# PEER expert stage: half of the replicated token rows moved to PSUM, bank ring cut to four, V-row ring lengthened to nine

A Trainium2 kernel in raw Bass, reviewed for correctness before it was run.

## The reference

~~~python
import math
import jax
import jax.numpy as jnp
from jax import lax
import numpy as np
D_MODEL = 1024
BATCH = 1
SEQ = 256
DEPTH = 1
DEC_BATCH = 8
DEC_SEQ = 4
PAST_LEN = 1024
PAGE_SIZE = 128
MLA_HEADS = 8
MLA_NOPE = 64
MLA_ROPE = 32
MLA_V = 64
Q_LORA = 384
KV_LORA = 256
MLA_SCALE = (MLA_NOPE + MLA_ROPE) ** -0.5
DSA_HEADS = 8
DSA_KV_HEADS = 2
DSA_HEAD_DIM = 64
DSA_SCALE = DSA_HEAD_DIM ** -0.5
IDX_HEADS = 8
IDX_DIM = 64
IDX_ROPE = 32
IDX_TOPK_MAX = 256
IDX_W_SCALE = (IDX_HEADS * IDX_DIM) ** -0.5
REL_BUCKETS = 32
REL_MAX_DIST = 128
PEER_HEADS = 8
PEER_NKEYS = 128
PEER_EXPERTS = PEER_NKEYS * PEER_NKEYS
PEER_QDIM = 256
PEER_HALF = PEER_QDIM // 2
PEER_TOPK = 16
PEER_CHUNK = 256
ROPE_THETA = 10000.0
NORM_EPS = 1e-6
Q_BLOCK = 128
SPLITS = (Q_LORA, KV_LORA, MLA_ROPE, DSA_HEADS * DSA_HEAD_DIM, DSA_KV_HEADS * DSA_HEAD_DIM,
          DSA_KV_HEADS * DSA_HEAD_DIM, IDX_HEADS * IDX_DIM, IDX_DIM, IDX_HEADS)
D_IN = sum(SPLITS)
MIX_WIDTH = MLA_HEADS * MLA_V + DSA_HEADS * DSA_HEAD_DIM
kernel_name = 'hybrid_mla_dsa_peer_step'
def rmsnorm(x, g):
    xf = x.astype(jnp.float32)
    y = xf * lax.rsqrt(jnp.mean(xf * xf, axis=-1, keepdims=True) + NORM_EPS)
    return y.astype(x.dtype) * g
def rope(x, pos):
    half = x.shape[-1] // 2
    inv = ROPE_THETA ** (-jnp.arange(half, dtype=jnp.float32) / half)
    ang = pos.astype(jnp.float32)[:, None, None] * inv
    cos, sin = jnp.cos(ang), jnp.sin(ang)
    xf = x.astype(jnp.float32)
    x1, x2 = xf[..., :half], xf[..., half:]
    return jnp.concatenate([x1 * cos - x2 * sin, x2 * cos + x1 * sin], axis=-1).astype(x.dtype)
def rel_bucket(dist):
    max_exact = REL_BUCKETS // 2
    n = jnp.maximum(dist, 0)
    nf = jnp.maximum(n, 1).astype(jnp.float32)
    large = max_exact + (jnp.log(nf / max_exact) / math.log(REL_MAX_DIST / max_exact)
                         * (REL_BUCKETS - max_exact)).astype(jnp.int32)
    large = jnp.minimum(large, REL_BUCKETS - 1)
    return jnp.where(n < max_exact, n, large)
def to_blocks(a):
    b, s = a.shape[:2]
    return a.reshape((b, s // Q_BLOCK, Q_BLOCK) + a.shape[2:]).swapaxes(0, 1)
def from_blocks(a):
    nb, b, qb = a.shape[:3]
    return a.swapaxes(0, 1).reshape((b, nb * qb) + a.shape[3:])
def take_rows(rows, idx):
    return jax.vmap(lambda r, i: r[i])(rows, idx)
def mixer_inputs(xn, pos, w_in, g_q, w_uq, g_kv, w_uk):
    b, s, _ = xn.shape
    cuts = tuple(int(c) for c in np.cumsum(SPLITS)[:-1])
    c_q, c_kv, k_r, q_b, k_b, v_b, q_i, k_i, w_i = jnp.split(xn @ w_in, cuts, axis=-1)
    c_q = rmsnorm(c_q, g_q)
    q = (c_q @ w_uq).reshape(b, s, MLA_HEADS, MLA_NOPE + MLA_ROPE)
    q_lat = jnp.einsum('bshn,chn->bshc', q[..., :MLA_NOPE], w_uk)
    q_rope = rope(q[..., MLA_NOPE:], pos)
    c_kv = rmsnorm(c_kv, g_kv)
    k_rope = rope(k_r[:, :, None, :], pos)[:, :, 0]
    q_b = q_b.reshape(b, s, DSA_KV_HEADS, DSA_HEADS // DSA_KV_HEADS, DSA_HEAD_DIM)
    k_b = k_b.reshape(b, s, DSA_KV_HEADS, DSA_HEAD_DIM)
    v_b = v_b.reshape(b, s, DSA_KV_HEADS, DSA_HEAD_DIM)
    q_i = q_i.reshape(b, s, IDX_HEADS, IDX_DIM)
    q_i = jnp.concatenate([rope(q_i[..., :IDX_ROPE], pos), q_i[..., IDX_ROPE:]], axis=-1)
    k_i = jnp.concatenate([rope(k_i[:, :, None, :IDX_ROPE], pos)[:, :, 0], k_i[..., IDX_ROPE:]], axis=-1)
    w_i = w_i * IDX_W_SCALE
    return q_lat, q_rope, c_kv, k_rope, q_b, k_b, v_b, q_i, k_i, w_i
def mla_logits(q_lat, q_rope, ckv, krope):
    s = jnp.einsum('bthc,bsc->bhts', q_lat, ckv) + jnp.einsum('bthr,bsr->bhts', q_rope, krope)
    return s.astype(jnp.float32) * MLA_SCALE
def mla_out(o_lat, w_uv):
    b, t = o_lat.shape[:2]
    return jnp.einsum('bthc,chv->bthv', o_lat, w_uv).reshape(b, t, MLA_HEADS * MLA_V)
def mla_prompt(q_lat, q_rope, c_kv, k_rope, w_uv):
    b, s = c_kv.shape[:2]
    kpos = jnp.arange(s)
    def block(args):
        ql, qr, qpos = args
        logits = mla_logits(ql, qr, c_kv, k_rope)
        logits = jnp.where((kpos[None, :] <= qpos[:, None])[None, None], logits, -jnp.inf)
        p = jax.nn.softmax(logits, axis=-1).astype(c_kv.dtype)
        return jnp.einsum('bhts,bsc->bthc', p, c_kv)
    qpos = jnp.arange(s).reshape(s // Q_BLOCK, Q_BLOCK)
    o_lat = from_blocks(lax.map(block, (to_blocks(q_lat), to_blocks(q_rope), qpos)))
    return mla_out(o_lat, w_uv)
def mla_sample(q_lat, q_rope, c_kv, k_rope, w_uv, cache_ckv, cache_krope, layer, page_table):
    b, t = c_kv.shape[:2]
    past = page_table.shape[1] * PAGE_SIZE
    ckv_past = cache_ckv[layer, page_table].reshape(b, past, KV_LORA)
    kr_past = cache_krope[layer, page_table].reshape(b, past, MLA_ROPE)
    causal = jnp.arange(t)[None, :] <= jnp.arange(t)[:, None]
    logits = jnp.concatenate(
        [mla_logits(q_lat, q_rope, ckv_past, kr_past),
         jnp.where(causal[None, None], mla_logits(q_lat, q_rope, c_kv, k_rope), -jnp.inf)], axis=-1)
    p = jax.nn.softmax(logits, axis=-1).astype(c_kv.dtype)
    o_lat = (jnp.einsum('bhts,bsc->bthc', p[..., :past], ckv_past)
             + jnp.einsum('bhts,bsc->bthc', p[..., past:], c_kv))
    return mla_out(o_lat, w_uv)
def indexer_scores(q_i, w_i, k_i):
    a = jax.nn.relu(jnp.einsum('bthd,bsd->bths', q_i, k_i).astype(jnp.float32))
    return jnp.einsum('bth,bths->bts', w_i.astype(jnp.float32), a)
def dsa_attend(q, k_sel, v_sel, s_sel, qpos, rel_bias):
    b, t, g, r, d = q.shape
    dist = qpos[None, :, None] - s_sel
    bias = rel_bias[rel_bucket(dist)].astype(jnp.float32)
    bias = bias.transpose(0, 1, 3, 2).reshape(b, t, g, r, -1)
    logits = jnp.einsum('btgrd,btkgd->btgrk', q, k_sel).astype(jnp.float32) * DSA_SCALE + bias
    logits = jnp.where((dist >= 0)[:, :, None, None, :], logits, -jnp.inf)
    p = jax.nn.softmax(logits, axis=-1).astype(v_sel.dtype)
    return jnp.einsum('btgrk,btkgd->btgrd', p, v_sel).reshape(b, t, g * r * d)
def dsa_prompt(q_b, k_b, v_b, q_i, k_i, w_i, rel_bias):
    b, s = k_b.shape[:2]
    topk = min(IDX_TOPK_MAX, s // 4)
    kpos = jnp.arange(s)
    def block(args):
        qb, qib, wib, qpos = args
        sc = indexer_scores(qib, wib, k_i)
        sc = jnp.where((kpos[None, :] <= qpos[:, None])[None], sc, -jnp.inf)
        _, idx = lax.top_k(sc, topk)
        return dsa_attend(qb, take_rows(k_b, idx), take_rows(v_b, idx), idx, qpos, rel_bias)
    qpos = jnp.arange(s).reshape(s // Q_BLOCK, Q_BLOCK)
    return from_blocks(lax.map(block, (to_blocks(q_b), to_blocks(q_i), to_blocks(w_i), qpos)))
def gather_rows(pool, layer, new_rows, page_table, idx):
    b, t, k = idx.shape
    past = page_table.shape[1] * PAGE_SIZE
    ip = jnp.minimum(idx, past - 1)
    phys = jnp.take_along_axis(page_table, (ip // PAGE_SIZE).reshape(b, t * k), axis=1).reshape(b, t, k)
    from_pool = pool[layer, phys, ip % PAGE_SIZE]
    from_new = take_rows(new_rows, jnp.clip(idx - past, 0, new_rows.shape[1] - 1))
    is_past = (idx < past).reshape(idx.shape + (1,) * (from_pool.ndim - 3))
    return jnp.where(is_past, from_pool, from_new)
def dsa_sample(q_b, k_b, v_b, q_i, k_i, w_i, cache_k, cache_v, cache_kidx, layer, page_table, qpos, rel_bias):
    b, t = k_b.shape[:2]
    past = page_table.shape[1] * PAGE_SIZE
    topk = min(IDX_TOPK_MAX, (past + t) // 4)
    kidx_past = cache_kidx[layer, page_table].reshape(b, past, IDX_DIM)
    causal = jnp.arange(t)[None, :] <= jnp.arange(t)[:, None]
    sc = jnp.concatenate([indexer_scores(q_i, w_i, kidx_past),
                          jnp.where(causal[None], indexer_scores(q_i, w_i, k_i), -jnp.inf)], axis=-1)
    _, idx = lax.top_k(sc, topk)
    k_sel = gather_rows(cache_k, layer, k_b, page_table, idx)
    v_sel = gather_rows(cache_v, layer, v_b, page_table, idx)
    return dsa_attend(q_b, k_sel, v_sel, idx, qpos, rel_bias)
def peer_ffn(x, w_pq, sub_keys, u_emb, v_emb):
    n, d = x.shape
    xp = jnp.pad(x, ((0, -n % PEER_CHUNK), (0, 0))).reshape(-1, PEER_CHUNK, d)
    def chunk(xc):
        c = xc.shape[0]
        q = (xc @ w_pq).reshape(c, PEER_HEADS, 2, PEER_HALF)
        s = jnp.einsum('chpd,hpkd->chpk', q, sub_keys).astype(jnp.float32)
        sv, si = lax.top_k(s, PEER_TOPK)
        cand = (sv[:, :, 0, :, None] + sv[:, :, 1, None, :]).reshape(c, PEER_HEADS, -1)
        cid = (si[:, :, 0, :, None] * PEER_NKEYS + si[:, :, 1, None, :]).reshape(c, PEER_HEADS, -1)
        cv, ci = lax.top_k(cand, PEER_TOPK)
        eid = jnp.take_along_axis(cid, ci, axis=-1)
        gate = jax.nn.softmax(cv, axis=-1)
        act = jax.nn.gelu(jnp.einsum('chkd,cd->chk', u_emb[eid], xc), approximate=False)
        return jnp.einsum('chk,chkd->cd', (gate * act.astype(jnp.float32)).astype(xc.dtype), v_emb[eid])
    return lax.map(chunk, xp).reshape(-1, d)[:n]
def peer_block(h, g_ffn, w_pq, sub_keys, u_emb, v_emb):
    xn = rmsnorm(h, g_ffn)
    return h + peer_ffn(xn.reshape(-1, h.shape[-1]), w_pq, sub_keys, u_emb, v_emb).reshape(h.shape)
def setup_inputs(seed: int = 0) -> dict:
    key = jax.random.key(seed)
    ks = jax.random.split(key, 24)
    f32 = jnp.float32
    n_pages = PAST_LEN // PAGE_SIZE
    n_used = DEC_BATCH * n_pages
    n_pool = n_used + n_used // 4
    def nrm(k, shape, scale=1.0):
        return jax.random.normal(k, shape, f32) * scale
    def gain(k, shape):
        return 1.0 + 0.02 * jax.random.normal(k, shape, f32)
    page_table = jax.random.permutation(ks[7], n_pool)[:n_used].reshape(DEC_BATCH, n_pages).astype(jnp.int32)
    return {
        'x_prompt': nrm(ks[0], (BATCH, SEQ, D_MODEL)),
        'x_sample': nrm(ks[1], (DEC_BATCH, DEC_SEQ, D_MODEL)),
        'cache_ckv': nrm(ks[2], (DEPTH, n_pool, PAGE_SIZE, KV_LORA)),
        'cache_krope': nrm(ks[3], (DEPTH, n_pool, PAGE_SIZE, MLA_ROPE)),
        'cache_k': nrm(ks[4], (DEPTH, n_pool, PAGE_SIZE, DSA_KV_HEADS, DSA_HEAD_DIM)),
        'cache_v': nrm(ks[5], (DEPTH, n_pool, PAGE_SIZE, DSA_KV_HEADS, DSA_HEAD_DIM)),
        'cache_kidx': nrm(ks[6], (DEPTH, n_pool, PAGE_SIZE, IDX_DIM)),
        'page_table': page_table,
        'rel_bias': nrm(ks[8], (REL_BUCKETS, DSA_HEADS), 0.5),
        'g_attn': gain(ks[9], (DEPTH, D_MODEL)),
        'w_in': nrm(ks[10], (DEPTH, D_MODEL, D_IN), D_MODEL ** -0.5),
        'g_q': gain(ks[11], (DEPTH, Q_LORA)),
        'w_uq': nrm(ks[12], (DEPTH, Q_LORA, MLA_HEADS * (MLA_NOPE + MLA_ROPE)), Q_LORA ** -0.5),
        'g_kv': gain(ks[13], (DEPTH, KV_LORA)),
        'w_uk': nrm(ks[14], (DEPTH, KV_LORA, MLA_HEADS, MLA_NOPE), KV_LORA ** -0.5),
        'w_uv': nrm(ks[15], (DEPTH, KV_LORA, MLA_HEADS, MLA_V), KV_LORA ** -0.5),
        'w_out': nrm(ks[16], (DEPTH, MIX_WIDTH, D_MODEL), MIX_WIDTH ** -0.5),
        'g_ffn': gain(ks[17], (DEPTH, D_MODEL)),
        'w_pq': nrm(ks[18], (DEPTH, D_MODEL, PEER_HEADS * PEER_QDIM), D_MODEL ** -0.5),
        'peer_keys': nrm(ks[19], (DEPTH, PEER_HEADS, 2, PEER_NKEYS, PEER_HALF), PEER_HALF ** -0.5),
        'peer_u': nrm(ks[20], (DEPTH, PEER_EXPERTS, D_MODEL), D_MODEL ** -0.5),
        'peer_v': nrm(ks[21], (DEPTH, PEER_EXPERTS, D_MODEL), PEER_HEADS ** -0.5),
        'g_final': gain(ks[22], (D_MODEL,)),
    }
def reference(x_prompt, x_sample, cache_ckv, cache_krope, cache_k, cache_v, cache_kidx, page_table,
              rel_bias, g_attn, w_in, g_q, w_uq, g_kv, w_uk, w_uv, w_out, g_ffn, w_pq, peer_keys,
              peer_u, peer_v, g_final):
    hp, hs = x_prompt, x_sample
    pos_p = jnp.arange(x_prompt.shape[1])
    pos_s = page_table.shape[1] * PAGE_SIZE + jnp.arange(x_sample.shape[1])
    rows_p = [[], [], [], [], []]
    rows_s = [[], [], [], [], []]
    for l in range(DEPTH):
        q_lat, q_rope, c_kv, k_rope, q_b, k_b, v_b, q_i, k_i, w_i = mixer_inputs(
            rmsnorm(hp, g_attn[l]), pos_p, w_in[l], g_q[l], w_uq[l], g_kv[l], w_uk[l])
        mix = jnp.concatenate([mla_prompt(q_lat, q_rope, c_kv, k_rope, w_uv[l]),
                               dsa_prompt(q_b, k_b, v_b, q_i, k_i, w_i, rel_bias)], axis=-1)
        hp = hp + mix @ w_out[l]
        hp = peer_block(hp, g_ffn[l], w_pq[l], peer_keys[l], peer_u[l], peer_v[l])
        for lst, a in zip(rows_p, (c_kv, k_rope, k_b, v_b, k_i)):
            lst.append(a)
        q_lat, q_rope, c_kv, k_rope, q_b, k_b, v_b, q_i, k_i, w_i = mixer_inputs(
            rmsnorm(hs, g_attn[l]), pos_s, w_in[l], g_q[l], w_uq[l], g_kv[l], w_uk[l])
        mix = jnp.concatenate([
            mla_sample(q_lat, q_rope, c_kv, k_rope, w_uv[l], cache_ckv, cache_krope, l, page_table),
            dsa_sample(q_b, k_b, v_b, q_i, k_i, w_i, cache_k, cache_v, cache_kidx, l, page_table,
                       pos_s, rel_bias)], axis=-1)
        hs = hs + mix @ w_out[l]
        hs = peer_block(hs, g_ffn[l], w_pq[l], peer_keys[l], peer_u[l], peer_v[l])
        for lst, a in zip(rows_s, (c_kv, k_rope, k_b, v_b, k_i)):
            lst.append(a)
    y_prompt = rmsnorm(hp, g_final)
    y_sample = rmsnorm(hs, g_final)
    new_ckv_p, new_krope_p, new_k_p, new_v_p, new_kidx_p = [jnp.stack(r, axis=0) for r in rows_p]
    new_ckv_s, new_krope_s, new_k_s, new_v_s, new_kidx_s = [jnp.stack(r, axis=0) for r in rows_s]
    return (y_prompt, y_sample, new_ckv_p, new_krope_p, new_k_p, new_v_p, new_kidx_p,
            new_ckv_s, new_krope_s, new_k_s, new_v_s, new_kidx_s)
_drawn_inputs = setup_inputs
def setup_inputs(seed=0):
    import zlib
    import numpy as np
    out = dict(_drawn_inputs(seed))
    spreads = {}
    factors = {'g_q': 5.995, 'g_kv': 2.679, 'g_final': 7.918, 'g_ffn': 2.861}
    for name, (base, spread) in spreads.items():
        noise = np.random.default_rng([zlib.crc32(name.encode()), seed]).standard_normal(out[name].shape)
        drawn = base * np.exp(spread * noise) if base else spread * noise
        out[name] = jnp.asarray(drawn.astype(out[name].dtype))
    for name, factor in factors.items():
        out[name] = (out[name] * factor).astype(out[name].dtype)
    return out
~~~

## The kernel before

This version passed the check below.

Parts that the change does not touch are left out, as marked.

~~~python
import math
from contextlib import ExitStack
import numpy as np
import concourse.bass as bass
from concourse import mybir
F32 = mybir.dt.float32
U32 = mybir.dt.uint32
I32 = mybir.dt.int32
ALU = mybir.AluOpType
ACT = mybir.ActivationFunctionType
AX = mybir.AxisListType
DM, SEQ, NB, NT, PAST, PAGE = 1024, 256, 8, 4, 1024, 128
NPG = PAST // PAGE
NH, NOPE, ROPE, VD = 8, 64, 32, 64
QL, KVL = 384, 256
KG, HD = 2, 64
HR = NH // KG
IDX = 64
QKD = IDX + ROPE
EPS = 1e-6
MLA_SCALE = (NOPE + ROPE) ** -0.5
DSA_SCALE = HD ** -0.5
IDX_W = (NH * IDX) ** -0.5
TOPK_P, TOPK_S = 64, 256
REL_B = 32
KEYS, EXPERTS, PTOP = 128, 128 * 128, 16
P = [128, 128, NB * NT]
ROW0 = [0, 128, 256]
SPL = [QL, KVL, ROPE, NH * HD, KG * HD, KG * HD, NH * IDX, IDX, NH]
OFF = [sum(SPL[:i]) for i in range(len(SPL))]
O_CQ, O_CKV, O_KR, O_QB, O_KB, O_VB, O_QI, O_KI, O_WI = OFF
DIN = sum(SPL)
ZC = [512, 512, 512, DIN - 1536]
SK = PAST + NB * NT
UC = [(0, 512), (512, 512), (1024, NB * NT)]
NEG = -1e30
TAKEN = -3e38
GU = 1156
WIDE_C, SHORT_C = 753, 33
WD = 383
WS = 1031
FIRST_IN, HOT_IN, POST_IN, CONSTS_IN = 16 * 2, 16 * 2, 16 * 5, 16 * 5
NRING = 6
SHARED = 4800
NW = 2
CW = 256
RU, RV, RD = 7, 8, 4
PAIR = 2
WIDE = 128 // PAIR
RC = 8 * PAIR
GELU_LAG, SUM_LAG, V_LAG = 3, 8, 5
W_IN, W_PQ, W_HEADS, W_PROMPT, W_INDEX, W_MID = 1, 2, 4, 5, 4, {"m": 3, "d": 2}
GB, GRP, BLK, SUB = 4, 2, 256, 4
STEPS = GRP * SUB
CHOOSE, EARLY = 2, 40
PRELOADED = 4
SLOTS = [128, 128, 32]
BASE = [sum(SLOTS[:t]) for t in range(3)]
FRONT = 5 * W_IN + 4 * W_HEADS + 8 * W_PQ + 16 * CHOOSE
SHARES = [16 * CHOOSE, FRONT + 12 + 9 * W_PROMPT, FRONT + 3 * W_INDEX + 2 * STEPS * sum(W_MID.values())]
PARTS = [[(0, 1), (1, 1), (2, 2), (4, 2), (6, 2)]] + [[(2 * c, 2) for c in range(4)]] * 2
CHOSEN = [sum(len(p) for p in PARTS[:t]) for t in range(3)]
U_GUESTS = [(24, 118), (144, sum(SLOTS) - 1)]
U_PLACE, U_LAST, U_USE = [], [], []
for n in range(sum(SLOTS)):
    places = [*range(RU), *(RU + i for i, (a, b) in enumerate(U_GUESTS) if a <= n <= b)]
    last = {p: max([m for m in range(n) if U_PLACE[m] == p], default=-1) for p in places}
    U_PLACE.append(min(places, key=lambda p: (last[p], p)))
    U_LAST.append(last[U_PLACE[n]])
    U_USE.append(U_PLACE[:n].count(U_PLACE[n]))
FIRST_SLOT = [0, EARLY, 128, 256]
def free(ap, *dims):
    return bass.AP(ap.tensor, ap.offset, [list(ap.ap[0])] + [list(d) for d in dims])
def build(nc, inp, cst, out, scr_b, scr_d, scr_s, scr_z1, scr_z2):
    ctx = ExitStack()
    with ctx:
        def sb(name, shape, dt=F32):
            return ctx.enter_context(nc.sbuf_tensor(name, shape, dt))
        def sem(name):
            return ctx.enter_context(nc.semaphore(name))
        ident = sb("ident", [128, 128])
        ropet = sb("ropet", [128, 3, 64])
        wide_c = sb("wide_consts", [128, WIDE_C])
        tri, sel32, sel64 = wide_c[:, 0:256], wide_c[:, 256:288], wide_c[:, 288:288 + WIDE]
        iota16 = wide_c[:, 352:368]
        newmask, rowsum = (wide_c[:, at:at + GRP * 32].rearrange("p (g c) -> p g c", g=GRP) for at in (368, 432))
        first_u = sb("first_u", [128, DM])
        g_turned = sb("g_attn_turned", [128, 8])
        g_ffn = sb("g_ffn_sb", [128, DM])
        g_fin = sb("g_fin_sb", [128, DM])
        g_q = sb("g_q_sb", [128, QL])
        g_kv = sb("g_kv_sb", [128, KVL])
        short_c = sb("short_consts", [32, SHORT_C])
        newmask_i, ones = short_c[:, 0:32], short_c[:, 32:33]
        rep_fan, eps = wide_c[0:64, 496:752], wide_c[:, 752:753]
        rep = rep_fan[0:32, :].rearrange("p (b c) -> p b c", b=NB)
        w_uq = sb("w_uq_sb", [128, 3, NH * QKD])
        uk_t = sb("uk_t", [128, HR, KVL])
        w_uv = sb("w_uv_sb", [128, 2, NH * VD])
        keys_t = sb("keys_t", [128, 16, KEYS])
        bias_d = sb("bias_d", [128, NH, 256])
        more_u = sb("more_u", [128, DM])
        x_b = [sb(f"x{i}", [128, DM]) for i in range(2)]
        x = [x_b[t % 2] for t in range(3)]
        xr = sb("xr", [128, PAIR, DM])
        eid = [sb(f"eid{t}", [128, SLOTS[t]], U32) for t in range(3)]
        gate = [sb(f"gate{t}", [128, SLOTS[t]]) for t in range(3)]
        ckv_nat = sb("ckv_nat", [128, 3, KVL])
        v_nat = sb("v_nat", [128, 3, 128])
        ckv_t = sb("ckv_t", [128, 2, 288])
        kk_t = sb("kk_t", [QKD, 288])
        kb_t = sb("kb_t", [128, 288])
        small = sb("small", [128, 128 + NB * NPG])
        page_sb = small[0:1, 128:128 + NB * NPG].bitcast(I32)
        rows = sb("rows", [128, 13, DM])
        rows_f = rows[:, :, :].rearrange("p a b -> p (a b)")
        u_ring = [first_u[:, :], more_u[:, :]] + [rows[:, i, :] for i in range(5)] + [b[:, :] for b in x_b]
        v_ring = [rows[:, i, :] for i in (5, 6, 7, 12, 8, 9, 10, 11)]
        spread = [sb(f"spread{i}", [128, PAIR, WIDE]) for i in range(RD)]
        dots = sb("dots", [128, RC])
        gelus = sb("gelus", [128, RC])
        wts = sb("wts", [128, RC])
        wflat = sb("wring", [128, NW * 8 * CW])
        zflat = sb("z", [128, 2048])
        z = zflat[:, 0:DIN]
        xt_2 = sb("xt_2", [128, 256])
        kr_2 = sb("kr_2", [128, BLK])
        xt_f = sb("xt", [128, 1024])
        xt = [xt_f[:, 0:8 * P[t]].rearrange("p (k n) -> p k n", k=8) for t in range(3)]
        mix_f = sb("mix_t", [128, 1024])
        xn2 = mix_f
        mix_t = [mix_f[:, 0:8 * P[t]].rearrange("p (k n) -> p k n", k=8) for t in range(3)]
        ql_f = sb("ql_t", [128, 2048])
        ql_t = ql_f[:, :].rearrange("p (c h n) -> p c h n", c=2, h=NH)
        qq_t = sb("qq_t", [QKD, NH, 128])
        qn_t = sb("qn_t", [128, HR, 128])
        qb_t = sb("qb_t", [128, HR, 128])
        cq_t = qn_t[:, 0:3, :]
        qp_t = [qb_t, qn_t]
        shared = sb("shared", [128, SHARED])
        used = [0]
        def carve(base, at, parts, *shape):
            n = int(np.prod(shape))
            a = base[0:parts, at:at + n]
            if len(shape) == 1:
                return a
            names = "abc"[:len(shape)]
# ... lines 148 to 182 left out
        relu_s = [carve(shared, used[0] - 256 * (5 - 2 * i), 128, 512) for i in range(2)]
        wexp = carve(xt_f, 768, 32, GRP, 128)
        wcol = small[:, 112:112 + GRP]
        ql_s = carve(ql_f, 0, 128, 2, NB, 32)
        i_bias_s = carve(ql_f, 512, 64, SK)
        i_s, bias_s = i_bias_s[0:32, :], i_bias_s[32:64, :]
        q_rope_s = carve(ql_f, 1568, 128, GRP, 128)
        qq_s = qq_t[:, 0:2, :].rearrange("p h n -> p (h n)").rearrange("p (b q) -> p b q", q=32)
        o_s = carve(xt_f, 0, 128, 2, NH, 32)
        q_idx_s = carve(xt_f, 0, 128, 4, 64)
        qblk = carve(xt_f, 512, 128, NB, 32)
        used[0] = 0
        sc = region("sc", 128, 4, KEYS)
        sv = region("sv", 128, 16, PTOP)
        si = region("si", 128, 16, PTOP)
        si_u = region("si_u", 128, 16, PTOP).bitcast(U32)
        cv = region("cv", 128, NH, PTOP)
        ci = region("ci", 128, NH, PTOP).bitcast(U32)
        ca = region("ca", 128, NH, PTOP).bitcast(U32)
        ea = region("ea", 128, NH * PTOP)
        eb = region("eb", 128, NH * PTOP)
        eu = region("eu", 128, NH * PTOP).bitcast(U32)
        gt = region("gt", 128, NH, PTOP)
        q_pre = [shared[:, 2304 + 128 * i:2432 + 128 * i] for i in range(2)]
        cand = ql_f[:, 0:512].rearrange("p (h c) -> p h c", h=2)
        hot = ql_f[:, 512:1024].rearrange("p (s c) -> p s c", c=16)
        lodge = [rows_f[:, 0:4096], rows_f[:, 4096:8192], rows_f[:, 8192:12288], wflat[:, :]]
        LODGED = [[("in", 0), ("out", 0), ("pq", 1)], [("in", 1), ("out", 1), ("pq", 2)], [("in", 2), ("pq", 3)], [("in", 3)]]
        first_pq = [f[:, :].rearrange("p (k c) -> p k c", k=8) for f in (zflat, ql_f)]
        xr_f = xr[:, :, :].rearrange("p a b -> p (a b)")
        bias_df = bias_d[:, :, :].rearrange("p h k -> p (h k)")
        zs = [z, z, bias_df[0:32, 0:DIN]]
        z1_kept = xr_f[:, 0:1024]
        z2_kept = [f[:, :, :].rearrange("p a b -> p (a b)") for f in spread]
        junk = [z[:, 0:DM], shared[:, 0:DM], shared[0:32, 2 * DM:3 * DM]]
        x_root = [small[0:128, 5 + t:6 + t] for t in range(3)]
        x_in_sb = [x[0], x[1], shared[0:32, DM:2 * DM]]
        xt_in = [xt[0], rows_f[:, 12288:13312].rearrange("p (k n) -> p k n", k=8), xt_2[:, :].rearrange("p (k n) -> p k n", k=8)]
        hot_u = ql_f[0:32, 0:GU]
        relb = small[0:32, 120:128]
        bias_row = bias_df[0:NH, 0:GU]
        acc = ctx.enter_context(nc.psum_tensor("acc", [128, DM], F32))
        banks = [ctx.enter_context(nc.psum_tensor(f"bank{i}", [128, 512], F32)) for i in range(NRING)]
        bank_full = [sem(f"bank{i}_full") for i in range(NRING)]
        bank_free = [sem(f"bank{i}_free") for i in range(NRING)]
        turn = {}
        def take(pe, name):
            n = turn[name] = len(turn)
            if n >= NRING:
                pe.wait_ge(bank_free[n % NRING], n // NRING)
            return banks[n % NRING]
        def full(ins, name):
            ins.then_inc(bank_full[turn[name] % NRING], 1)
        def ready(eng, name):
            n = turn[name]
            eng.wait_ge(bank_full[n % NRING], n // NRING + 1)
            return banks[n % NRING]
        def drained(ins, name):
            ins.then_inc(bank_free[turn[name] % NRING], 1)
        def read_done(eng, name):
            n = turn[name]
            eng.wait_ge(bank_free[n % NRING], n // NRING + 1)
        class Signal:
            def __init__(self, name, steps, unit=1):
                self.sem, self.unit, self.sent = sem(name), unit, 0
                self.at = {k: i + 1 for i, k in enumerate(steps)}
            def send(self, ins, step):
                self.sent += 1
                assert self.at[step] == self.sent, (self.at, step)
                ins.then_inc(self.sem, self.unit)
            def wait(self, eng, step):
                eng.wait_ge(self.sem, self.at[step] * self.unit)
# ... lines 255 to 267 left out
        PLACES = {(1, "out"): (0, 1, 2, 3), (1, "pq"): (0, 1, 2, 0, 1, 2, 0, 1),
                  (2, "out"): (0, 1, 2, 3), (2, "pq"): (0, 1, 2, 0, 1, 2, 0, 1)}
        CHUNKS = [(t, w, c) for t in (1, 2) for w, n in (("out", 4), ("pq", 8)) for c in range(n)]
        page_ids_in = sem("page_ids_in")
# ... lines 272 to 281 left out
        HG = [NH * P[1] * (t + 1) // 512 for t in (0, 1)]
        probs_ready = Signal("probs_ready", [(k, t, g) for t in (0, 1) for k in "md" for g in range(HG[t])])
        STEPS_S = [(k, e) for k in "md" for e in range(STEPS)]
        GROUPS_S = [(k, g) for k in "md" for g in range(GRP)]
# ... lines 286 to 296 left out
        ROOTS = [("x", 0), ("x", 1), ("x", 2), ("z", 0), ("h", 0), ("z", 1), ("h", 1), ("z", 2), ("y", 0), ("h", 2), ("y", 1),
# ... lines 298 to 319 left out
        def lodged(eng, w, c):
            i = [k for k in range(4) if (w, c) in LODGED[k]][0]
            eng.wait_ge(lodge_in[i], 16 * (LODGED[i].index((w, c)) + 1))
            return lodge_view(lodge[i], w, c)
        u_in = [sem(f"u{i}_in") for i in range(RU + 2)]
        v_in = [sem(f"v{i}_in") for i in range(RV)]
        dots_done = sem("dots_done")
        spread_done, sums_done = sem("spread_weights_of_quads_done"), sem("sums_of_quads_done")
# ... lines 328 to 330 left out
        class Experts:
# ... lines 332 to 351 left out
            def rest(self, t, slots=None):
                while self.n < BASE[t] + (slots or SLOTS[t]):
                    self.slot(t, self.n)
                    self.n += 1
        block = ctx.enter_context(nc.Block())
        T = nc.tensor
        V = nc.vector
        A = nc.scalar
# ... lines 360 to 364 left out
        def _(pe):
# ... lines 366 to 390 left out
            def sum_slot(t, n):
                if n % PAIR < PAIR - 1:
                    return
                m, u = P[t], n // PAIR
                if u == BASE[t] // PAIR:
                    if t:
                        y_ready.wait(pe, t - 1)
                    for c in range(2):
                        mm(acc[0:m, c * 512:(c + 1) * 512], ident[0:m, 0:m], x[t][0:m, c * 512:(c + 1) * 512], True, False)
                pe.wait_ge(spread_done, u + 1)
                for j in range(PAIR):
                    v = u * PAIR + j
                    pe.wait_ge(v_in[v % RV], (v // RV + 1) * 16)
                for c in range(2):
                    for j in range(PAIR):
                        g, m = (WIDE * j, WIDE) if t < 2 else (0, 32)
                        i = mm(acc[g:g + m, c * 512:c * 512 + 512], spread[u % RD][:, j, 0:m],
                               v_ring[(u * PAIR + j) % RV][:, c * 512:c * 512 + 512], False, False)
                i.then_inc(sums_done, 1)
            experts = Experts("PE", sum_slot, SUM_LAG)
            share = experts.share
            def transpose_x(t, what):
                for c in range(2):
                    b = take(pe, (what, t, c))
                    src = x_in_sb[t] if what == "x" else xn2
                    for j in range(4):
                        k = 4 * c + j
# ... lines 418 to 704 left out
            def first_query_product():
                pe.wait_ge(first_pq_in, 32)
                pe.wait_ge(keys_in, 16)
                for h, part in enumerate("ab"):
                    b = take(pe, ("pq", part, 0))
                    for q in range(2):
                        for k in range(8):
                            i = mm(b[:, q * 128:(q + 1) * 128], first_pq[h][:, k, q * 128:(q + 1) * 128], xt[0][:, k, :], k == 0, k == 7)
                    full(i, ("pq", part, 0))
                    read_done(pe, ("pq", part, 0))
                    b = take(pe, ("sc", part, 0))
                    for q in range(2):
                        i = mm(b[:, q * 128:(q + 1) * 128], qp_t[0][:, 2 * h + q, :], keys_t[:, 2 * h + q, :])
                    full(i, ("sc", part, 0))
            def query_product(c, t):
                n = P[t]
                b = take(pe, ("pq", c, t))
                for half in range(2 if t == 2 else 0):
                    w = chunk_wait((t, "pq", 2 * c + half))
                    for k in range(8):
                        i = blocks_of_sample(b, half, xt[t][:, k, :], w[:, k, :], k)
                    if half == 0:
                        w_even_used.send(i, (t, "pq", 2 * c))
                        share(W_PQ)
                for q in range(4 if t < 2 else 0):
                    w = lodged(pe, "pq", c)[:, q // 2, :, :] if t == 0 else chunk_wait((t, "pq", 2 * c + q // 2))
                    j = q % 2
                    for k in range(8):
                        i = mm(b[:, q * n:(q + 1) * n], w[:, k, j * 128:(j + 1) * 128], xt[t][:, k, 0:n], k == 0, k == 7)
                    if t and q == 1:
                        w_even_used.send(i, (t, "pq", 2 * c))
                        share(W_PQ)
                full(i, ("pq", c, t))
                if t:
                    share(W_PQ)
                read_done(pe, ("pq", c, t))
                if t == 2:
                    b = take(pe, ("pqt", c, t))
# ... lines 743 to 805 left out
        def _(act):
            def copy(name, o, i, last=True, scale=1.0):
                c = A.activation(o, i, ACT.Copy, scale=scale)
                if last:
                    drained(c, name)
# ... lines 811 to 815 left out
            def keep_z1(c):
                b = ready(act, ("z", c, 1))
                o = z1_kept[:, c * 512:c * 512 + 512] if c < 2 else z[:, c * 512:c * 512 + ZC[c]]
                copy(("z", c, 1), o, b[:, 0:ZC[c]], scale=x_root[1])
            def keep_z2(c):
                b, last = ready(act, ("z2", c)), ZC[c] - 384
                copy(None, z2_kept[c][0:96, :], b[0:96, 0:128], False, x_root[2][0:96, :])
                copy(("z2", c), z2_kept[c][96:128, 0:last], b[96:128, 0:last], scale=x_root[2][96:128, :])
            def gelu_slot(t, n):
                if n % PAIR < PAIR - 1:
                    return
                u = n // PAIR
                k = u * PAIR % RC
                act.wait_ge(dots_done, n + 1)
                link(A, A.activation(gelus[:, k:k + PAIR], dots[:, k:k + PAIR], ACT.Gelu))
                for i in range(PAIR):
                    g = A.activation(wts[:, k + i:k + i + 1], gelus[:, k + i:k + i + 1], ACT.Copy,
                                     scale=gate[t][:, n - BASE[t] - PAIR + 1 + i:n - BASE[t] - PAIR + 2 + i])
                link(A, g)
                if u >= RD:
                    act.wait_ge(sums_done, u - RD + 1)
                m, sel = (WIDE, sel64) if t < 2 else (32, sel32)
                for i in range(PAIR):
                    g = A.activation(spread[u % RD][:, i, 0:m], sel[:, 0:m], ACT.Copy, scale=wts[:, k + i:k + i + 1])
                g.then_inc(spread_done, 1)
            experts = Experts("Activation", gelu_slot, GELU_LAG)
# ... lines 842 to 846 left out
            def y_root(t):
                n = P[t]
                a = small[0:n, 12:13]
                act.wait_ge(sums_done, (BASE[t] + SLOTS[t]) // PAIR)
                if t:
                    y_ready.wait(act, t - 1)
                junk = shared[0:n, 2560:2560 + DM] if t else xn2[0:n, :]
                link(A, A.activation(junk, acc[0:n, :], ACT.Square, accum_out=a))
                root_ready.send(A.activation(a, a, ACT.Sqrt, bias=eps[0:n, :], scale=1.0 / DM), ("y", t))
            def split(a, m, n):
                return a.rearrange("p (a b) -> p a b", a=m)[:, :, 0:n]
# ... lines 858 to 862 left out
            def heads_part(t):
# ... lines 864 to 886 left out
                for c in range(2):
# ... lines 888 to 890 left out
                    else:
                        for rows_, scale in ((slice(0, IDX), 1.0), (slice(IDX, QKD), MLA_SCALE)):
                            copy(("qq", t, c), free(qq_s[rows_, 0, 16 * c:16 * c + 1], (NT, 4), (32, NB), (1, NT)),
                                 free(b[rows_, 0:1], (32, 4), (NT, NB), (1, NT)), scale != 1.0, scale)
                share(W_HEADS)
                for u in range(4):
# ... lines 897 to 1031 left out
            def queries(c, t):
                name = ("pq", c, t)
                b = ready(act, name)
                if t == 2:
# ... lines 1036 to 1041 left out
            for t in tiles:
# ... lines 1043 to 1045 left out
                if t == 0:
                    b = ready(act, ("z", 0, 0))
                    copy(("z", 0, 0), z[:, 0:512], b[:, :], scale=x_root[0])
                    bias_rows()
            for c in range(1, 4):
                b = ready(act, ("z", c, 0))
                copy(("z", c, 0), z[:, c * 512:c * 512 + ZC[c]], b[:, 0:ZC[c]], scale=x_root[0])
            x_root_ready.wait(act, 2)
            for c in range(2):
                keep_z2(c)
            for t in tiles:
# ... lines 1057 to 1083 left out
                    experts.rest(t - 1)
                    if t == 2:
                        y_root(1)
                else:
                    for h, part in enumerate("ab"):
                        b = ready(act, ("pq", part, 0))
                        copy(("pq", part, 0), qp_t[0][:, 2 * h:2 * h + 2, :], split(b[:, 0:256], 2, 128))
                    gate_exps(t, 0)
                    queries(1, t)
                    keep_z1(2)
                    queries(2, t)
                    act.wait_ge(z2_out, 16 * 16)
                    for c in range(4):
                        if c == 1:
                            keep_z1(3)
                            queries(3, t)
                        experts.advance(CHOOSE)
                        experts.advance(CHOOSE)
                        gate_exps(t, c + 1)
                        experts.advance(CHOOSE)
                        experts.advance(CHOOSE)
            experts.rest(2)
            y_root(2)
        @block.vector
        def _(dve):
            def dot_slot(t, n):
                k, j = n % RC, n % PAIR if t < 2 else 0
                u = u_ring[U_PLACE[n]]
                dve.wait_ge(u_in[U_PLACE[n]], (U_USE[n] + 1) * 16)
                V.tensor_tensor_reduce(out=u, in0=u, in1=xr[:, j, :], scale=1.0, scalar=0.0,
                                       op0=ALU.mult, op1=ALU.add, accum_out=dots[:, k:k + 1]).then_inc(dots_done, 1)
            def replicate(t):
                if t:
                    dve.wait_ge(dots_done, BASE[t])
                m = WIDE if t < 2 else 32
                for j in range(PAIR if t < 2 else 1):
                    for q in range(128 // m):
                        i = V.tensor_copy(xr[m * q:m * q + m, j, :], xn2[m * j:m * j + m, :])
                link(V, i)
            experts = Experts("DVE", dot_slot, 0)
            share = experts.share
            def mean_square(src, width, col, junk):
                n = src.shape[0]
                a = small[0:n, col:col + 1]
                link(V, V.tensor_tensor_reduce(out=junk, in0=src, in1=src, scale=1.0, scalar=0.0, op0=ALU.mult,
                                               op1=ALU.add, accum_out=a))
                return V.tensor_scalar(a, a, 1.0 / width, EPS, ALU.mult, ALU.add)
            def norm(src, gain, o, col):
                a = small[0:src.shape[0], col:col + 1]
                return V.scalar_tensor_tensor(out=o, in0=src, scalar=a, in1=gain, op0=ALU.mult, op1=ALU.mult)
            def rms(src, gain, o, step, sig, t):
                square_ready.send(mean_square(src, DM, 4, o), step)
                root_ready.wait(dve, step)
                a = small[0:src.shape[0], 4:5]
                link(V, V.reciprocal(a, a))
                sig.send(norm(src, gain, o, 4), t)
                sig.wait(dve, t)
            def rope(t, src, heads, stride, o, o_stride):
                n = P[t]
                cc = free(ropet[0:n, t, 0:1], (0, heads), (1, 32))
                for half in range(2):
                    other = src.offset + 16 * (1 - half)
                    V.tensor_tensor(rope_b[0:n, 0:heads, 16 * half:16 * half + 16],
                                    bass.AP(src.tensor, other, [list(src.ap[0]), [stride, heads], [1, 16]]),
                                    free(ropet[0:n, t, 32 + 16 * half:33 + 16 * half], (0, heads), (1, 16)), ALU.mult)
                link(V, V.tensor_tensor(rope_a[0:n, 0:heads, :], free(src, (stride, heads), (1, 32)), cc, ALU.mult))
                return V.tensor_tensor(free(o, (o_stride, heads), (1, 32)), rope_a[0:n, 0:heads, :],
                                       rope_b[0:n, 0:heads, :], ALU.add)
            def finish(t):
# ... lines 1153 to 1156 left out
                if t == 2:
                    dve.wait_ge(y_out, 32)
                y_ready.send(norm(acc[0:n, :], g_fin[0:n, :], xn2[0:n, :], 12), t)
                y_ready.wait(dve, t)
            def post(t):
# ... lines 1162 to 1423 left out
            def spread_slots(t, p, o, a):
                m, every = (WIDE, PAIR) if t < 2 else (32, 1)
                k0, k1 = (16 * h for h in (PARTS[t][p][0], sum(PARTS[t][p])))
                for j in range(every):
# ... lines 1428 to 1437 left out
            for t in tiles:
                n = P[t]
                dve.wait_ge(x_in[t], 16)
                square_ready.send(mean_square(x_in_sb[t][0:n, :], DM, 5 + t, junk[t]), ("x", t))
                if t == 0:
                    x_turned(0)
# ... lines 1444 to 1452 left out
            for t in tiles:
# ... lines 1454 to 1473 left out
                for c in range(2):
                    read_done(dve, ("wo", c, t))
                rms(x[t][0:n, :], g_ffn[0:n, :], xn2[0:n, :], ("h", t), xn2_ready, t)
                share(W_IN)
                for c in range(4):
# ... lines 1479 to 1486 left out
                    else:
                        best_keys(t, 0, 1, ("sc", "a", 0))
                        ready(dve, ("pq", "b", 0))
                        choose(t, 0, lambda: None)
                        dve.wait_ge(z1_out, 16)
                        replicate(0)
                        best_keys(t, 1, 1, ("sc", "b", 0))
                        choose(t, 1, lambda: experts.advance(CHOOSE))
                if t:
                    experts.rest(t - 1)
                    replicate(t)
                    experts.rest(t, 6)
                    if t == 2:
                        finish(1)
            experts.rest(2)
            finish(2)
            assert handovers["PE"] == handovers["Activation"] == handovers["DVE"]
            for t in (1, 2):
                assert sum(w for u, w in handovers["DVE"] if u == t) == SHARES[t], (t, sum(w for u, w in handovers["DVE"] if u == t))
        @block.gpsimd
        def _(pool):
            read_done(pool, ("bias", 2))
            nc.gpsimd.dma_start(scr_b, bias_row).then_inc(bias_row_out, 16)
            pool.wait_ge(bias_row_out, 16)
            nc.gpsimd.dma_start(scr_s.rearrange("(h t) c -> h t c", h=NH), bass.AP(scr_b.tensor, 0, [[GU, NH], [0, NT], [1, WS]])
                                ).then_inc(scr_s_out, 16)
            nc.gpsimd.dma_start(scr_d, bass.AP(scr_b.tensor, GU - 384, [[0, 128], [GU, NH], [1, WD]])).then_inc(scr_d_out, 16)
            pool.wait_ge(scr_d_out, 16)
            nc.gpsimd.dma_start(bias_d[:, :, :], bass.AP(scr_d.tensor, 127, [[NH * WD - 1, 128], [WD, NH], [1, 256]])
                                ).then_inc(bias_in, 16)
            def fetch_v(n):
                t = [k for k in tiles if n >= BASE[k]][-1]
                if n in (0, 3, 4):
                    ready(pool, {0: ("pq", 2, 0), 3: ("z", 3, 1), 4: ("pq", 3, 0)}[n])
                if n >= RV:
                    pool.wait_ge(sums_done, (n - RV) // PAIR + 1)
                nc.gpsimd.indirect_dma_start(
                    out=v_ring[n % RV], out_offset=None, in_=inp["peer_v"],
                    in_offset=bass.IndirectOffsetOnAxis(ap=eid[t][:, n - BASE[t]:n - BASE[t] + 1], axis=0)
                ).then_inc(v_in[n % RV], 16)
            for t in tiles:
                for j in range(SLOTS[t]):
                    n = BASE[t] + j
                    if j in [h * SLOTS[t] // 8 for h, _ in PARTS[t]]:
                        pool.wait_ge(slots_ready, CHOSEN[t] + [h * SLOTS[t] // 8 for h, _ in PARTS[t]].index(j) + 1)
                    if n == 2:
                        ready(pool, ("pq", 1, 0))
                    if n == U_GUESTS[0][0]:
                        pool.wait_ge(sums_done, 1)
                    if n == U_GUESTS[1][0]:
                        pool.wait_ge(sums_done, BASE[1] // PAIR + 1)
                    if U_LAST[n] >= 0:
                        pool.wait_ge(dots_done, U_LAST[n] + 1)
                    nc.gpsimd.indirect_dma_start(
                        out=u_ring[U_PLACE[n]], out_offset=None, in_=inp["peer_u"],
                        in_offset=bass.IndirectOffsetOnAxis(ap=eid[t][:, j:j + 1], axis=0)).then_inc(u_in[U_PLACE[n]], 16)
                    if n >= V_LAG:
                        fetch_v(n - V_LAG)
            for n in range(BASE[2] + SLOTS[2] - V_LAG, BASE[2] + SLOTS[2]):
                fetch_v(n)
        @block.sync
        def _(sp):
            def load(o, i, s):
# ... lines 1550 to 1557 left out
            assert 16 * len(post_consts) == POST_IN
            consts = [(wide_c[:, :], cst["wide"]), (short_c[:, :], cst["short"]), (g_ffn[:, :], bcast(inp["g_ffn"], DM)),
                      (w_uv[:, :, :], inp["w_uv"]), (g_fin[:, :], bcast(inp["g_final"], DM))]
            assert 16 * len(consts) == CONSTS_IN
            def lodge_columns(w, c):
# ... lines 1563 to 1574 left out
            def chunk_used(n):
# ... lines 1576 to 1578 left out
                else:
                    ready(sp, ({"out": "wo", "pq": "pq"}[w], c // 2, t))
            page_of = []
            def chunks(t, w, first, last, ids=0):
                for c in range(first, last):
                    n = CHUNKS.index((t, w, c))
                    if w == "pq":
                        chunk_used([m for m in range(n) if place(m) == place(n)][-1])
                    chunk(n)
# ... lines 1588 to 1623 left out
            def output(t):
                y_ready.wait(sp, t)
                o = out["y_p"][t * 128:(t + 1) * 128, :] if t < 2 else out["y_s"]
                sp.dma_start(o, xn2[0:P[t], :]).then_inc(y_out, 16)
            lodge_columns("in", 0)
            load(relb, inp["rel_bias"], hot_in)
# ... lines 1630 to 1656 left out
            read_done(sp, ("z", 1, 1))
            sp.dma_start(scr_z1, z1_kept).then_inc(z1_out, 16)
            ready(sp, ("wo", 0, 0))
            lodge_columns("pq", 1)
            ready(sp, ("wo", 1, 0))
            lodge_columns("pq", 2)
            for c in range(4):
                store_z2(c)
            ready(sp, ("z", 2, 1))
            lodge_columns("pq", 3)
            sp.wait_ge(z1_out, 16)
            read_done(sp, ("z", 3, 1))
# ... lines 1669 to 1674 left out
            sp.wait_ge(page_ids_in, 16)
            chunks(1, "pq", 0, 3, PRELOADED)
            logits_sb.wait(sp, ("d", 1, HG[1] - 1))
            sp.wait_ge(z2_out, 16 * 16)
            sp.dma_start(zs[2], scr_z2).then_inc(z_in, 16)
            chunks(1, "pq", 3, 8, PRELOADED)
            ready(sp, ("pq", 2, 1))
            index_pages(0)
            ready(sp, ("pq", 3, 1))
            index_pages(1)
            step_pages("m", 0)
# ... lines 1686 to 1713 left out
            chunks(2, "out", 3, 4)
            chunks(2, "pq", 0, 8)
            output(1)
            output(2)
            sp.wait_ge(y_out, 48)
            sp.wait_ge(stored_z, 240)
def shape_constants():
    f = np.float32
    pos = np.concatenate([np.arange(SEQ), np.tile(PAST + np.arange(NT), NB)]).astype(f)
# ... lines 1723 to 1746 left out
    c = {
        "ident": np.eye(128),
        "rope": rope.reshape(3, 128, 64).transpose(1, 0, 2),
        "wide": np.concatenate([tri, sel, np.tile(np.arange(16), (128, 1)), newmask.reshape(128, -1), rowsum.reshape(128, -1),
                                np.concatenate([rep.reshape(32, -1), np.tile(fan, (1, 2)), np.zeros((64, 256))], 0),
# ... lines 1752 to 1756 left out
def laid_out(inputs):
# ... lines 1758 to 1762 left out
    half = NH * VD
    mixed = a["w_out"][0, half:].reshape(KG, HR, HD, DM).transpose(1, 0, 2, 3).reshape(half, DM)
    a["g_attn"] = a["g_attn"][0].reshape(8, 128).T
    a["w_out"] = columns(np.concatenate([a["w_out"][0, 0:half], mixed], 0))
# ... lines 1767 to 1770 left out
    a["peer_keys"] = a["peer_keys"][0].transpose(3, 0, 1, 2).reshape(128, 2 * NH, KEYS)
    pool = a["cache_k"].shape[1]
    a["cache_ckv"] = a["cache_ckv"][0]
    a["cache_krope"] = a["cache_krope"][0].transpose(0, 2, 1)
    a["cache_kidx"] = a["cache_kidx"][0].transpose(0, 2, 1)
    a["cache_kv"] = np.concatenate([a.pop("cache_k")[0].reshape(pool, PAGE, 128).transpose(0, 2, 1),
                                    a.pop("cache_v")[0].reshape(pool, PAGE, 128)], 2)
    return a
INPUTS = ["x_prompt", "x_sample", "cache_ckv", "cache_krope", "cache_kv", "cache_kidx", "page_table",
          "rel_bias", "g_attn", "w_in", "g_q", "w_uq", "g_kv", "w_uk", "w_uv", "w_out", "g_ffn", "w_pq", "peer_keys",
          "peer_u", "peer_v", "g_final"]
OUTPUTS = {"y_p": (SEQ, DM), "y_s": (32, DM), "ckv_p": (SEQ, KVL), "kr_p": (SEQ, ROPE), "k_p": (SEQ, 128),
           "v_p": (SEQ, 128), "ki_p": (SEQ, IDX), "ckv_s": (32, KVL), "kr_s": (32, ROPE), "k_s": (32, 128),
           "v_s": (32, 128), "ki_s": (32, IDX)}
SHAPES = [(1, SEQ, DM), (NB, NT, DM), (1, 1, SEQ, KVL), (1, 1, SEQ, ROPE), (1, 1, SEQ, KG, HD), (1, 1, SEQ, KG, HD),
          (1, 1, SEQ, IDX), (1, NB, NT, KVL), (1, NB, NT, ROPE), (1, NB, NT, KG, HD), (1, NB, NT, KG, HD),
          (1, NB, NT, IDX)]
def kernel(**inputs):
# ... lines 1789 to 1793 left out
    for name in INPUTS:
        a = np.ascontiguousarray(laid[name])
        arrays[f"in_{name}"] = a
        inp[name] = nc.dram_tensor(f"in_{name}", a.shape, mybir.dt.from_np(a.dtype), kind="ExternalInput").ap()
    inp["peer_u"], inp["peer_v"] = (inp[n].rearrange("l e d -> (l e) d") for n in ("peer_u", "peer_v"))
    for name, a in shape_constants().items():
        arrays[f"const_{name}"] = a
        cst[name] = nc.dram_tensor(f"const_{name}", a.shape, F32, kind="ExternalInput").ap()
    for name, shape in OUTPUTS.items():
        out[name] = nc.dram_tensor(f"out_{name}", shape, F32, kind="ExternalOutput").ap()
    scr_b = nc.dram_tensor("bias_rows", (NH, GU), F32, kind="Internal").ap()
    scr_d = nc.dram_tensor("bias_rows_prompt", (128, NH, WD), F32, kind="Internal").ap()
    scr_s = nc.dram_tensor("bias_rows_sample", (32, WS), F32, kind="Internal").ap()
    scr_z1 = nc.dram_tensor("z_prompt_1", (128, 1024), F32, kind="Internal").ap()
    scr_z2 = nc.dram_tensor("z_sample", (32, DIN), F32, kind="Internal").ap()
# ... lines 1809 to 1812 left out
~~~

## The change

The change gives the prefetch of `peer_v` rows one more buffer without using more SBUF. The even half of the replicated tokens moves out of `xr` into a two-bank PSUM tensor `xr_even`, and the 4 KiB per partition this frees becomes `more_v`, the new first place of `v_ring`. To pay for the two PSUM banks, the matmul bank ring shrinks from six to four. The odd half stays in SBUF as `xr_odd`, which also holds `z1_kept`, and the early guards in `fetch_v` move up by one because every old place moved up by one.

~~~diff
--- before.py
+++ after.py
@@ -39,13 +39,13 @@
 WIDE_C, SHORT_C = 753, 33
 WD = 383
 WS = 1031
 FIRST_IN, HOT_IN, POST_IN, CONSTS_IN = 16 * 2, 16 * 2, 16 * 5, 16 * 5
-NRING = 6
+NRING = 4
 SHARED = 4800
 NW = 2
 CW = 256
-RU, RV, RD = 7, 8, 4
+RU, RV, RD = 7, 9, 4
 PAIR = 2
 WIDE = 128 // PAIR
 RC = 8 * PAIR
 GELU_LAG, SUM_LAG, V_LAG = 3, 8, 5
@@ -101,9 +101,10 @@
         bias_d = sb("bias_d", [128, NH, 256])
         more_u = sb("more_u", [128, DM])
         x_b = [sb(f"x{i}", [128, DM]) for i in range(2)]
         x = [x_b[t % 2] for t in range(3)]
-        xr = sb("xr", [128, PAIR, DM])
+        xr_odd = sb("xr_odd", [128, DM])
+        more_v = sb("more_v", [128, DM])
         eid = [sb(f"eid{t}", [128, SLOTS[t]], U32) for t in range(3)]
         gate = [sb(f"gate{t}", [128, SLOTS[t]]) for t in range(3)]
         ckv_nat = sb("ckv_nat", [128, 3, KVL])
         v_nat = sb("v_nat", [128, 3, 128])
@@ -114,9 +115,9 @@
         page_sb = small[0:1, 128:128 + NB * NPG].bitcast(I32)
         rows = sb("rows", [128, 13, DM])
         rows_f = rows[:, :, :].rearrange("p a b -> p (a b)")
         u_ring = [first_u[:, :], more_u[:, :]] + [rows[:, i, :] for i in range(5)] + [b[:, :] for b in x_b]
-        v_ring = [rows[:, i, :] for i in (5, 6, 7, 12, 8, 9, 10, 11)]
+        v_ring = [more_v[:, :]] + [rows[:, i, :] for i in (5, 6, 7, 12, 8, 9, 10, 11)]
         spread = [sb(f"spread{i}", [128, PAIR, WIDE]) for i in range(RD)]
         dots = sb("dots", [128, RC])
         gelus = sb("gelus", [128, RC])
         wts = sb("wts", [128, RC])
@@ -208,12 +209,11 @@
         hot = ql_f[:, 512:1024].rearrange("p (s c) -> p s c", c=16)
         lodge = [rows_f[:, 0:4096], rows_f[:, 4096:8192], rows_f[:, 8192:12288], wflat[:, :]]
         LODGED = [[("in", 0), ("out", 0), ("pq", 1)], [("in", 1), ("out", 1), ("pq", 2)], [("in", 2), ("pq", 3)], [("in", 3)]]
         first_pq = [f[:, :].rearrange("p (k c) -> p k c", k=8) for f in (zflat, ql_f)]
-        xr_f = xr[:, :, :].rearrange("p a b -> p (a b)")
         bias_df = bias_d[:, :, :].rearrange("p h k -> p (h k)")
         zs = [z, z, bias_df[0:32, 0:DIN]]
-        z1_kept = xr_f[:, 0:1024]
+        z1_kept = xr_odd[:, :]
         z2_kept = [f[:, :, :].rearrange("p a b -> p (a b)") for f in spread]
         junk = [z[:, 0:DM], shared[:, 0:DM], shared[0:32, 2 * DM:3 * DM]]
         x_root = [small[0:128, 5 + t:6 + t] for t in range(3)]
         x_in_sb = [x[0], x[1], shared[0:32, DM:2 * DM]]
@@ -221,8 +221,10 @@
         hot_u = ql_f[0:32, 0:GU]
         relb = small[0:32, 120:128]
         bias_row = bias_df[0:NH, 0:GU]
         acc = ctx.enter_context(nc.psum_tensor("acc", [128, DM], F32))
+        xr_even = ctx.enter_context(nc.psum_tensor("xr_even", [128, DM], F32))
+        xr = [xr_even[:, :], xr_odd[:, :]]
         banks = [ctx.enter_context(nc.psum_tensor(f"bank{i}", [128, 512], F32)) for i in range(NRING)]
         bank_full = [sem(f"bank{i}_full") for i in range(NRING)]
         bank_free = [sem(f"bank{i}_free") for i in range(NRING)]
         turn = {}
@@ -1109,17 +1111,17 @@
             def dot_slot(t, n):
                 k, j = n % RC, n % PAIR if t < 2 else 0
                 u = u_ring[U_PLACE[n]]
                 dve.wait_ge(u_in[U_PLACE[n]], (U_USE[n] + 1) * 16)
-                V.tensor_tensor_reduce(out=u, in0=u, in1=xr[:, j, :], scale=1.0, scalar=0.0,
+                V.tensor_tensor_reduce(out=u, in0=u, in1=xr[j], scale=1.0, scalar=0.0,
                                        op0=ALU.mult, op1=ALU.add, accum_out=dots[:, k:k + 1]).then_inc(dots_done, 1)
             def replicate(t):
                 if t:
                     dve.wait_ge(dots_done, BASE[t])
                 m = WIDE if t < 2 else 32
                 for j in range(PAIR if t < 2 else 1):
                     for q in range(128 // m):
-                        i = V.tensor_copy(xr[m * q:m * q + m, j, :], xn2[m * j:m * j + m, :])
+                        i = V.tensor_copy(xr[j][m * q:m * q + m, :], xn2[m * j:m * j + m, :])
                 link(V, i)
             experts = Experts("DVE", dot_slot, 0)
             share = experts.share
             def mean_square(src, width, col, junk):
@@ -1515,10 +1517,10 @@
             nc.gpsimd.dma_start(bias_d[:, :, :], bass.AP(scr_d.tensor, 127, [[NH * WD - 1, 128], [WD, NH], [1, 256]])
                                 ).then_inc(bias_in, 16)
             def fetch_v(n):
                 t = [k for k in tiles if n >= BASE[k]][-1]
-                if n in (0, 3, 4):
-                    ready(pool, {0: ("pq", 2, 0), 3: ("z", 3, 1), 4: ("pq", 3, 0)}[n])
+                if n in (1, 4, 5):
+                    ready(pool, {1: ("pq", 2, 0), 4: ("z", 3, 1), 5: ("pq", 3, 0)}[n])
                 if n >= RV:
                     pool.wait_ge(sums_done, (n - RV) // PAIR + 1)
                 nc.gpsimd.indirect_dma_start(
                     out=v_ring[n % RV], out_offset=None, in_=inp["peer_v"],
~~~

## The check

The check is the build for the chip, then a run in the instruction-level simulator with its race detector on. The run must end, and the outputs must be finite and agree with the reference within bounds. The ways it can end:

A. it passes
B. a data race: two accesses to the same memory (SBUF, PSUM or DRAM) that nothing orders, a PSUM bank conflict among them
C. a semaphore race: a wait that different increments can meet, or an increment or clear that is not ordered with a wait and can change what the wait sees
D. deadlock or hang: instructions wait on each other for ever, whether the build finds the cycle, the simulator stops, or the run times out
E. NaN or inf turns up in an output or on the way
F. wrong values: finite, but they differ from the reference by more than the check allows
G. a read of memory that was never written or still holds another tile's data, or an access out of bounds
H. the build refuses the kernel: no space, an operand or instruction that the hardware rules do not allow, or a check of the builder such as low-precision accumulation
I. the chip stops the program with an error

## The review, before the run

**Space.** PSUM holds `acc` (2 banks), `xr_even` (2) and four ring banks, which is exactly 8. SBUF trades `[128, 2, 1024]` for two `[128, 1024]` tensors, so its use is unchanged.

**`xr_even`.** Only DVE writes it (`replicate`) and only DVE reads it (`dot_slot`), so no bank is shared between engines. The writes are fp32. `tensor_tensor_reduce` has one PSUM input (`in1`) and `u` from SBUF. The PSUM page of the Trainium skill allows VectorE 4-byte writes and one PSUM tensor input. Tile 2 writes all 128 partitions of `xr[0]` in four copies and uses only `j = 0`, so nothing unwritten is read.

**`xr_odd` / `z1_kept`.** ACT fills it and SP stores it after `read_done(sp, ("z", 1, 1))`. DVE waits `z1_out, 16` before `replicate(0)`. Safe.

**V ring counts.** `v_in` has nine semaphores. PE waits `(v // RV + 1) * 16`. Reuse waits `sums_done >= (n - 9) // 2 + 1`, which covers the pair that read row n-9. That pair needs V rows only up to n-8, so there is no cycle.

**V ring guards.** Places 1 to 3 are rows 5, 6, 7 (lodge 1, last user `("pq", 2)`). Place 4 is row 12 (`xt_in[1]`, read by the z products of tile 1). Places 5 to 8 are rows 8 to 11 (lodge 2, last user `("pq", 3)`). The guards at 1, 4, 5 are right for the V rows themselves.

**U ring in the same region.** This is the place that deserves the least trust. `u_ring` begins with `first_u`, `more_u`, then rows 0 to 4. The first seven slots take places 0 to 6 in order, so slot 6 lands in `u_ring[6] = rows[:, 4, :]`.

Row 4 is columns 4096 to 5119 of `rows_f`, which is the start of `lodge[1] = rows_f[:, 4096:8192]`. Its last tenant is `("pq", 2)`, a full 2×8×256 = 4096 columns. PE reads it in `query_product(2, 0)`.

The waits in Pool's slot loop before the U fetch of slot 6 are these:
- `slots_ready` at j = 0 only; the next part starts at j = 16.
- `ready(pool, ("pq", 1, 0))` at n = 2, which releases rows 0 to 3 only.
- `U_LAST[6] = -1`, so there is no `dots_done` wait.

Before the change, the iteration n = 5 called `fetch_v(0)`, which waited for `("pq", 2, 0)`. The U fetch of slot 6 came next in Pool's order, so it was covered by that wait. Now `fetch_v(0)` writes `more_v` without waiting. In iteration n = 6 the U fetch is issued first, and only then does `fetch_v(1)` wait for `("pq", 2, 0)`. The guard is one instruction too late.

Nothing else supplies the order. PE issues product 2 only after `read_done(pe, ("pq", 1, 0))`, while Pool proceeds as soon as product 1 is full. The indirect DMA into row 4 is therefore unordered with PE's reads of the query weights. It is also unordered with the SP load `lodge_columns("pq", 2)`, whose completion PE awaits through `lodge_in` but Pool does not. Only a semaphore orders these accesses. On a chip, query weights could be overwritten by an expert row.

**Ring of four.** Each `take` waits for the use four turns back. Around tile 0, product 1 reuses the bank of product a, which ACT has drained. If product 2 falls on the bank of `("sc", "b", 0)`, DVE's `best_keys` drains it before any dots. No cycle is visible, but parts of the PE and DVE order are left out, so a deadlock remains possible. Counts in `ready`, `read_done` and `take` follow `NRING` consistently.

**Numerics.** The same fp32 operands are used, with no new rounding.

Chances: A 7%, B 82%, C 1%, D 5%, E 1%, F 2%, G 1%, H 1%, I 0%.

Forecast: B.

## The result

The version failed with a data race.

~~~text
RaceCondition: Single-core race (core 0)
WRITE(rows) without proper synchronization with prior op WRITE(rows) that updates lodge1_in to 48, but this WRITE only waited on lodge1_in >= 32. Both are SDMA packets (numbered per (queue, engine) ring, over the whole run, in the order their producers registered them): prior is packets on HWDGE queue of SP (qSPDynamicHW) engines 0,1,2,3,4,5,6,7,8,9,10,11,12,13,14,15 (#35 on engine 0); current is packets on SWDGE queue 0 (qPoolDynamic) engines 0,1,2,3,4,5,6,7,8,9,10,11,12,13,14,15 (#11 on engine 0): different DMA queues, and nothing but a waited semaphore orders packets across queues. Remedy:  [cut]
Prior Instruction I-9753 :  SP DMACopy wait:S[bank3_full]>=12 out=[dt.float32@rows_set+4096:[[13312, 128], [2048, 2], [1, 2048]]] in=[dt.float32@in_w_pq_set+1048576:[[2048, 128], [262144, 2], [1, 2048]]] queue=qSPDynamicHW mode=Copy oob_is_err=True cce_op=AluOpType.bypass single_packet=False ant_dge_precooked=True  update:S[lodge1_in]+=16
Current Instruction I-7428 :  PL DMACopy out=[dt.float32@rows_set+4096:[[13312, 128], [1, 1024]]] in=[dt.float32@in_peer_u_set:[[1024, 16384], [1, 1024]], dt.uint32@eid0_set+6:[[128, 128], [1, 1]], R[Pool_last_index_7426]] queue=qPoolDynamic mode=Copy oob_is_err=True cce_op=AluOpType.bypass single_packet=False ant_dge_precooked=False  update:S[u6_in]+=16
~~~

## The repair

A later version passed the same check. Against the failing version:

~~~diff
--- before.py
+++ after.py
@@ -1512,33 +1512,33 @@
             pool.wait_ge(bias_row_out, 16)
             nc.gpsimd.dma_start(scr_s.rearrange("(h t) c -> h t c", h=NH), bass.AP(scr_b.tensor, 0, [[GU, NH], [0, NT], [1, WS]])
                                 ).then_inc(scr_s_out, 16)
             nc.gpsimd.dma_start(scr_d, bass.AP(scr_b.tensor, GU - 384, [[0, 128], [GU, NH], [1, WD]])).then_inc(scr_d_out, 16)
             pool.wait_ge(scr_d_out, 16)
             nc.gpsimd.dma_start(bias_d[:, :, :], bass.AP(scr_d.tensor, 127, [[NH * WD - 1, 128], [WD, NH], [1, 256]])
                                 ).then_inc(bias_in, 16)
             def fetch_v(n):
                 t = [k for k in tiles if n >= BASE[k]][-1]
-                if n in (1, 4, 5):
-                    ready(pool, {1: ("pq", 2, 0), 4: ("z", 3, 1), 5: ("pq", 3, 0)}[n])
+                if n in (4, 5):
+                    ready(pool, {4: ("z", 3, 1), 5: ("pq", 3, 0)}[n])
                 if n >= RV:
                     pool.wait_ge(sums_done, (n - RV) // PAIR + 1)
                 nc.gpsimd.indirect_dma_start(
                     out=v_ring[n % RV], out_offset=None, in_=inp["peer_v"],
                     in_offset=bass.IndirectOffsetOnAxis(ap=eid[t][:, n - BASE[t]:n - BASE[t] + 1], axis=0)
                 ).then_inc(v_in[n % RV], 16)
             for t in tiles:
                 for j in range(SLOTS[t]):
                     n = BASE[t] + j
                     if j in [h * SLOTS[t] // 8 for h, _ in PARTS[t]]:
                         pool.wait_ge(slots_ready, CHOSEN[t] + [h * SLOTS[t] // 8 for h, _ in PARTS[t]].index(j) + 1)
-                    if n == 2:
-                        ready(pool, ("pq", 1, 0))
+                    if n in (2, 6):
+                        ready(pool, ("pq", {2: 1, 6: 2}[n], 0))
                     if n == U_GUESTS[0][0]:
                         pool.wait_ge(sums_done, 1)
                     if n == U_GUESTS[1][0]:
                         pool.wait_ge(sums_done, BASE[1] // PAIR + 1)
                     if U_LAST[n] >= 0:
                         pool.wait_ge(dots_done, U_LAST[n] + 1)
                     nc.gpsimd.indirect_dma_start(
                         out=u_ring[U_PLACE[n]], out_offset=None, in_=inp["peer_u"],
                         in_offset=bass.IndirectOffsetOnAxis(ap=eid[t][:, j:j + 1], axis=0)).then_inc(u_in[U_PLACE[n]], 16)
~~~

## Which parts matter

Each of these was run through the same check:

- only the part of the repair at lines 1521 to 1522 (from `if n in (1, 4, 5):`) of the failing version: failed with a data race, as before
- only the part of the repair at lines 1534 to 1535 (from `if n == 2:`) of the failing version: passed the check

## Why

The fault is a wait that guarded two buffers and was moved as if it guarded only one. Before the change, `fetch_v` held `if n in (0, 3, 4):` and waited for `("pq", 2, 0)` at V row 0. The change added `more_v` as the first place of `v_ring`, so every older place moved up by one. The guard moved with them to `if n in (1, 4, 5):`.

For the V rows the shift is right. The same wait had also protected a U row, through program order on Pool.

The U side counts out as follows. For slots 0 to 6 an unused place always has `last` equal to -1, so `U_PLACE[n]` is n. Slot 6 goes to `u_ring[6]`, which is `rows[:, 4, :]`, columns 4096 to 5119. That lies inside `lodge[1]`, `rows_f[:, 4096:8192]`. The third tenant there is `("pq", 2)`, whose load brings `lodge1_in` to 48.

Pool issues each U fetch first and then calls `fetch_v(n - V_LAG)`, with `V_LAG` 5:

- Old code: trip n = 5 ends with `fetch_v(0)`, which waits for `("pq", 2, 0)`. The U fetch of trip n = 6 follows it, so it was ordered.
- New code: `fetch_v(0)` writes `more_v` and waits for nothing. Trip n = 6 issues the U fetch and only afterwards reaches `fetch_v(1)` and its wait.

For slot 6, `slots_ready` was waited at slot 0 and is next waited at slot 16. `ready(pool, ("pq", 1, 0))` concerns `lodge[0]`, and `U_LAST[6]` is -1.

The tool names exactly this pair. The current instruction is the Pool gather with index `eid0_set+6`, output `rows_set+4096` and update of `u6_in`. The prior one is SP's load of 4096 columns from `in_w_pq_set`, also at `rows_set+4096`. Its wait `S[bank3_full]>=12` fits turn 47, since 47 % 4 is 3 and 47 // 4 + 1 is 12. That matches `ready(sp, ("wo", 1, 0))` just before `lodge_columns("pq", 2)`.

"only waited on lodge1_in >= 32" says that the waits leading to the gather vouch only for the first two tenants. They presumably do so through PE, whose lines for `out` are left out.

The cure is `if n in (2, 6):` with `ready(pool, ("pq", {2: 1, 6: 2}[n], 0))`. At slot 6 Pool now waits, before the U fetch, for the `bank_full` increment on the last matmul of product 2. PE had waited for that load in `lodged` and has read the weights by then. This orders both SP's write and PE's reads before the gather, so it is a real ordering and does not merely silence the check. Run alone, this part passed.

Dropping V row 1 from the guard in `fetch_v` is tidying. `fetch_v(1)` runs in trip 6 after the new wait, which covers it. Run alone, this part failed with a data race as before; by itself it only removes a wait.

`NRING = 4`, `xr_even` in PSUM and `RV` at 9 remain in the passing version and are not at fault. The tool reported only the write against the write. That PE's reads of the same columns were unordered too follows from the code and was not reported separately. No run shows how often wrong data would result.

## On a chip

It could do harm on a chip. The Trainium skill's page "DMA: Bandwidth & Descriptors" says that nothing but a waited completion semaphore orders DMAs on different engines or queues, so a late `w_pq` load could overwrite the expert row, and an early gather could overwrite query weights that PE has still to read. Whether the timing would expose it was not run.

## The review in hindsight

The forecast was right, and the review found the exact place. The deciding step was to refuse to stop at "The guards at 1, 4, 5 are right for the V rows themselves" and to ask what else lives in `lodge[1]`. It mapped `u_ring[6]` to `rows[:, 4, :]`, listed the waits in Pool's slot loop before the U fetch of slot 6, and compared Pool's program order in trips 5 and 6 before and after the shift.

It put PE's reads of the weights first and SP's load second. The tool reported the load, which the review had also named as unordered, with `lodge_in` as the semaphore that Pool never waits on.

One loose step is in the ring paragraph: "product 1 reuses the bank of product a" is stated as fact, although the turn numbers depend on every `take` between the two, and parts of that order are not printed. It did not affect the forecast.

## What to carry to other kernels

When a ring gets a new first place and its guards are shifted, list every access that follows each old wait in the same engine's order, not only the ring that the wait was written for. A wait on one engine covers everything that engine issues after it, so moving it later by one trip can uncover another ring's first use of the same region. Where two rings fetched by one engine share a region with earlier tenants, put the wait directly before the first fetch that touches it, as the passing repair does at slot 6.
